# A change to a kernel

A Trainium2 kernel in raw Bass. Each change is traced through the code before it is run; then its result is given, and at the end why.

## The inputs

From the reference program:

~~~python
D_MODEL = 1024
BATCH = 1
SEQ = 256
DEPTH = 1
DEC_BATCH = 1
DEC_SEQ = 2048
PAST_LEN = 256
GRID_W = 64
GLA_HEADS = 4
GLA_DK = 64
GLA_DV = 128
GLA_LOWRANK = 16
GLA_GATE_NORM = 16.0
GLA_CHUNK = 64
ATT_HEADS = 8
ATT_KV_HEADS = 2
HEAD_DIM = 64
ROPE_AXIS_DIM = HEAD_DIM // 2
ROPE_THETA = 10000.0
Q_BLOCK = 128
D_FF = -(-8 * D_MODEL // (3 * 256)) * 256
N_MOD = 6
EPS = 1e-6
SPLIT_SIZES = (GLA_HEADS * GLA_DK, GLA_HEADS * GLA_DK, GLA_HEADS * GLA_DV, GLA_HEADS * GLA_DV,
               2 * GLA_LOWRANK, ATT_HEADS * HEAD_DIM, ATT_KV_HEADS * HEAD_DIM, ATT_KV_HEADS * HEAD_DIM)
D_IN_PROJ = sum(SPLIT_SIZES)
D_MIX = GLA_HEADS * GLA_DV + ATT_HEADS * HEAD_DIM
kernel_name = 'hybrid_gla_gqa_prefix_dit_step'
F32 = jnp.float32
_drawn_inputs = setup_inputs
def setup_inputs(seed: int = 0) -> dict:
    key = jax.random.key(seed)
    ks = jax.random.split(key, 24)
    nrm = jax.random.normal
    D = D_MODEL
    return {
        'x_prompt': nrm(ks[0], (BATCH, SEQ, D), F32),
        'x_sample': nrm(ks[1], (DEC_BATCH, DEC_SEQ, D), F32),
        'cache_k': nrm(ks[2], (DEC_BATCH, DEPTH, PAST_LEN, ATT_KV_HEADS, HEAD_DIM), F32),
        'cache_v': nrm(ks[3], (DEC_BATCH, DEPTH, PAST_LEN, ATT_KV_HEADS, HEAD_DIM), F32),
        'state_gla_fwd': nrm(ks[4], (DEC_BATCH, DEPTH, GLA_HEADS, GLA_DK, GLA_DV), F32),
        'state_gla_bwd': nrm(ks[5], (DEC_BATCH, DEPTH, GLA_HEADS, GLA_DK, GLA_DV), F32),
        'c': nrm(ks[6], (DEC_BATCH, D), F32),
        'c_ctx': nrm(ks[7], (D,), F32),
        'ada_w': nrm(ks[8], (DEPTH, D, N_MOD * D), F32) * D ** -0.5,
        'ada_b': nrm(ks[9], (DEPTH, N_MOD * D), F32) * 0.02,
        'norm1_g': 1.0 + 0.02 * nrm(ks[10], (DEPTH, D), F32),
        'norm2_g': 1.0 + 0.02 * nrm(ks[11], (DEPTH, D), F32),
        'w_in': nrm(ks[12], (DEPTH, D, D_IN_PROJ), F32) * D ** -0.5,
        'w_gk2': nrm(ks[13], (DEPTH, 2, GLA_LOWRANK, GLA_HEADS * GLA_DK), F32) * GLA_LOWRANK ** -0.5,
        'b_gk2': nrm(ks[14], (DEPTH, 2, GLA_HEADS * GLA_DK), F32) * 0.1,
        'gla_norm_g': 1.0 + 0.02 * nrm(ks[15], (DEPTH, GLA_DV), F32),
        'q_norm_g': 1.0 + 0.02 * nrm(ks[16], (DEPTH, HEAD_DIM), F32),
        'k_norm_g': 1.0 + 0.02 * nrm(ks[17], (DEPTH, HEAD_DIM), F32),
        'w_out': nrm(ks[18], (DEPTH, D_MIX, D), F32) * D_MIX ** -0.5,
        'w_ffn1': nrm(ks[19], (DEPTH, D, D_FF), F32) * D ** -0.5,
        'w_ffn3': nrm(ks[20], (DEPTH, D, D_FF), F32) * D ** -0.5,
        'w_ffn2': nrm(ks[21], (DEPTH, D_FF, D), F32) * D_FF ** -0.5,
        'final_g': 1.0 + 0.02 * nrm(ks[22], (D,), F32),
    }
def setup_inputs(seed=0):
    import zlib
    import numpy as np
    out = dict(_drawn_inputs(seed))
    spreads = {}
    factors = {'cache_k': 8.0,
     'cache_v': 8.0,
     'state_gla_fwd': 42.384,
     'state_gla_bwd': 41.289,
     'norm1_g': 3.301,
     'norm2_g': 12.319,
     'gla_norm_g': 7.974,
     'q_norm_g': 8.0,
     'k_norm_g': 8.142,
     'final_g': 7.956}
    for name, (base, spread) in spreads.items():
        noise = np.random.default_rng([zlib.crc32(name.encode()), seed]).standard_normal(out[name].shape)
        drawn = base * np.exp(spread * noise) if base else spread * noise
        out[name] = __import__('jax').numpy.asarray(drawn.astype(out[name].dtype))
    for name, factor in factors.items():
        out[name] = (out[name] * factor).astype(out[name].dtype)
    return out
~~~

## The kernel

This version passes the check below. Parts that the changes do not touch are left out, as marked.

~~~python
from contextlib import ExitStack
import numpy as np
import concourse.bass as bass
from concourse import mybir
F32 = mybir.dt.float32
F32R = mybir.dt.float32r
U32 = mybir.dt.uint32
ALU = mybir.AluOpType
ACT = mybir.ActivationFunctionType
AX = mybir.AxisListType
P = 128
D_MODEL = 1024
# ... lines 13 to 20 left out
DK = 64
# ... lines 22 to 25 left out
HD = 64
# ... lines 27 to 31 left out
CH = 64
# ... lines 33 to 37 left out
def wait(eng, sem, value):
    if not (isinstance(value, int) and value <= 0):
        eng.wait_ge(sem, value)
# ... lines 41 to 66 left out
class Phase:
# ... lines 68 to 72 left out
    def semaphores(self, names):
        new = [self.nc.alloc_semaphore(name=f"{self.name}_{n}") for n in names.split()]
        self.handles += new
        return new
# ... lines 77 to 79 left out
    def sb(self, name, shape, dt=F32):
        return self.stack.enter_context(self.nc.sbuf_tensor(f"{self.name}_{name}", shape, dt))
    def ps(self, name, cols=512):
        return self.stack.enter_context(self.nc.psum_tensor(f"{self.name}_{name}", [P, cols], F32))
def modulation(nc, g):
    NCH = N_MOD * D_MODEL // 512
    with ExitStack() as stack:
        ph = Phase(nc, stack, "mod")
        s = ph.s
        (s.rows, s.w0, s.w1, s.silu, s.tr, s.cT, s.acc, s.bias, s.out, s.back, s.mtr, s.mT, s.done) = ph.semaphores(
# ... lines 90 to 104 left out
        with nc.Block() as block:
            @block.sync
            def _(sp):
                sp.dma_start(g.ident[:, :], g.d_ident).then_inc(s.rows, 16)
                sp.dma_start(crow[0:KC, :], g.c.rearrange("a (k p) -> (a k) p", p=P)).then_inc(s.rows, 16)
                sp.dma_start(crow[KC:2 * KC, :], g.c_ctx.rearrange("(k p) -> k p", p=P)).then_inc(s.rows, 16)
                sp.dma_start(nrow[0:KC, :], g.norm1_g.rearrange("l (k p) -> (l k) p", p=P)).then_inc(s.rows, 16)
                sp.dma_start(nrow[KC:2 * KC, :], g.norm2_g.rearrange("l (k p) -> (l k) p", p=P)).then_inc(s.rows, 16)
                for r in range(2):
                    sp.dma_start(adab[r:r + 1, :], g.ada_b).then_inc(s.rows, 16)
                for n in range(2):
                    sp.dma_start(aw[:, n], ada_w[:, :, n * 512:(n + 1) * 512]).then_inc(s.w[n], 16)
                with sp.Fori(1, NCH // 2) as i:
                    for par in range(2):
                        sp.wait_ge(s.acc, i * 2 + (par - 1))
# ... lines 120 to 125 left out
            def _(act):
                act.wait_ge(s.rows, 16 * 7)
                act.activation(srow[:, :], crow[:, :], ACT.Silu).then_inc(s.silu, 1)
            @block.tensor
            def _(pe):
# ... lines 131 to 134 left out
                def chunk(n, half, par):
# ... lines 136 to 139 left out
                    last.then_inc(s.acc, 1)
# ... lines 141 to 148 left out
            def _(dve):
# ... lines 150 to 153 left out
                with dve.Fori(0, NCH // 2) as i:
                    for par in range(2):
                        dve.wait_ge(s.acc, i * 2 + (par + 1))
# ... lines 157 to 168 left out
class Front:
    def __init__(self, ph, s, g, norm, used):
        self.s, self.g, self.norm, self.used = s, g, norm, used
        (s.x0, s.x1, s.sq, s.ms, s.rstd, s.xn, s.tr, s.hT, s.hi, s.split) = ph.semaphores("x0 x1 sq ms rstd xn tr hT hi split")
# ... lines 173 to 178 left out
        self.hi = ph.sb("hi", [P, 2, KC, P], F32R)
        self.lo = ph.sb("lo", [P, 2, KC, P], F32R)
# ... lines 181 to 191 left out
    def normalise(self, dve, T):
        t, half, par = T
        dve.wait_ge(self.s.sq, t + 1)
        dve.tensor_scalar(self.ms[:, par, :], self.ss[:, par, :], 1.0 / D_MODEL, EPS, ALU.mult, ALU.add).then_inc(self.s.ms, 1)
        dve.wait_ge(self.s.rstd, t + 1)
        dve.tensor_scalar(self.x[:, par, :], self.x[:, par, :], self.rstd[:, par, :], None, ALU.mult).then_inc(self.s.xn, 1)
    def root(self, pool, T):
        t, half, par = T
        pool.wait_ge(self.s.ms, t + 1)
        pool.tensor_tensor(self.rstd[:, par, :], self.ms[:, par, :], self.g.neg_half[:, 0:1], ALU.pow).then_inc(self.s.rstd, 1)
# ... lines 202 to 217 left out
    def split(self, dve, T):
# ... lines 219 to 221 left out
        dve.tensor_copy(self.hi[:, par], self.hT[:, :, :]).then_inc(self.s.hi, 1)
        dve.wait_ge(self.s.hi, t + 1)
        dve.tensor_tensor(self.lo[:, par], self.hT[:, :, :], self.hi[:, par].bitcast(F32), ALU.subtract).then_inc(self.s.split, 1)
def load_split_weights(ph, s, w_dram, n_k, cols, w_hi, w_lo, stage):
    (s.w0, s.w1, s.w_hi, s.w_lo) = ph.semaphores("w0 w1 w_hi w_lo")
# ... lines 227 to 230 left out
    def act_part(act):
        for k in range(n_k):
            act.wait_ge([s.w0, s.w1][k % 2], 16 * (k // 2 + 1))
            act.activation(w_hi[:, k, :], stage[:, k % 2, 0:cols], ACT.Copy).then_inc(s.w_hi, 1)
# ... lines 235 to 247 left out
def attention_projection(nc, g):
    NH = AH + KVH
    with ExitStack() as stack:
        ph = Phase(nc, stack, "qkv")
        s = ph.s
        (s.gain, s.gmul, s.rope0, s.rope1, s.mq, s.mkv, s.eq, s.ekv, s.psq, s.ssh, s.msh, s.rsh, s.cs, s.qn, s.m1, s.m2,
         s.rot, s.hq, s.lo_q, s.hk, s.lo_k, s.vhi, s.vlo, s.ptr, s.eptr, s.eptk, s.qout0, s.qout1, s.cache) = ph.semaphores(
# ... lines 255 to 282 left out
        with nc.Block() as block:
            @block.sync
            def _(sp):
                q_g, k_g = g.q_norm_g, g.k_norm_g
                half = HD // 4
                with nc.allow_non_contiguous_dma(reason="gains"):
                    for n, gg in enumerate((q_g, k_g)):
                        sp.dma_start(gsrc[:, 2 * n, :], gg.to_broadcast([P, HD])).then_inc(s.gain, 16)
                        for a in range(2):
                            for h in range(2):
                                src = gg[:, (2 * a + 1 - h) * half:(2 * a + 2 - h) * half].to_broadcast([P, half])
# ... lines 294 to 315 left out
            def _(act):
                w_act(act)
                def step(U):
# ... lines 319 to 322 left out
                    if T := U.at(3):
# ... lines 324 to 326 left out
                        act.activation(qkv[:, par, 0:NQ], p_q[par][:, :], ACT.Copy).then_inc(s.eq, 1)
                        act.wait_ge(s.mkv, t + 1)
                        act.activation(qkv[:, par, NQ:D_ATT], p_kv[:, 0:D_ATT - NQ], ACT.Copy).then_inc(s.ekv, 1)
# ... lines 330 to 333 left out
                    if T := U.at(4):
                        t, hf, par = T
                        act.wait_ge(s.ptr, t + 1)
                        if isinstance(t, int) and t < 2:
# ... lines 338 to 340 left out
                        act.activation(qT[:, par], p_t[:, 0:AH * P].rearrange("p (h q) -> p h q", h=AH), ACT.Copy).then_inc(s.eptr, 1)
                        kt = key_tile(t)
                        col = kt * P
                        act.activation(g.keysT[:, :, :, bass.ds(col, P)],
                                       p_t[:, AH * P:(AH + 4) * P].rearrange("p (g a q) -> p g a q", g=KVH, a=2), ACT.Copy).then_inc(s.eptk, 1)
# ... lines 346 to 348 left out
            def _(dve):
                constant_parts(dve, khl)
                dve.wait_ge(s.gain, 16 * 10)
                for n in range(2):
                    dve.tensor_scalar(gain[:, n, 0:AH, :], bc(gsrc[:, n, :], 1, AH), HD ** -0.5, None, ALU.mult)
# ... lines 354 to 356 left out
                def step(U):
# ... lines 358 to 361 left out
                    if T := U.at(3):
# ... lines 363 to 366 left out
                        dve.tensor_scalar(msh[:, :], ssh[:, :], 1.0 / HD, EPS, ALU.mult, ALU.add).then_inc(s.msh, 1)
# ... lines 368 to 373 left out
                        dve.tensor_tensor(qn[:, :, :], qkv[:, par, 0:NH * HD].rearrange("p (h d) -> p h d", d=HD),
                                          bc(rsh[:, :], 2, HD), ALU.mult).then_inc(s.qn, 1)
# ... lines 376 to 379 left out
                        dve.tensor_tensor(m1[:, :, :], qn[:, :, :], cs[:, 0], ALU.mult).then_inc(s.m1, 1)
# ... lines 381 to 393 left out
            def _(pool):
                pool.wait_ge(s.gmul, 1)
                def step(U):
                    if T := U.at(0):
                        fr.root(pool, T)
                    if T := U.at(3):
# ... lines 400 to 403 left out
                        pool.tensor_tensor(cs[:, 0], gain[:, 0], bc(rope[:, par, 0, :], 1, NH), ALU.mult)
                        pool.tensor_tensor(cs[:, 1], gain[:, 1], bc(rope[:, par, 1, :], 1, NH), ALU.mult).then_inc(s.cs, 1)
                        pool.wait_ge(s.msh, t + 1)
                        pool.tensor_tensor(rsh[:, :], msh[:, :], g.neg_half[:, 0:NH], ALU.pow).then_inc(s.rsh, 1)
# ... lines 408 to 411 left out
                        for e in range(2):
                            last = pool.tensor_tensor(v5[0][:, :, e, :], v5[1][:, :, 1 - e, :], v5[2][:, :, e, :], ALU.mult)
# ... lines 414 to 416 left out
            def _(pe):
                pe.wait_ge(s.w_lo, KC)
                def step(U):
                    if T := U.at(1):
                        fr.transpose(pe, T)
                    if T := U.at(2):
# ... lines 423 to 425 left out
                        for k in range(KC):
                            last = split_product(pe, p_q[par][:, :], ((fr.hi[:, par, k], fr.lo[:, par, k]),
# ... lines 428 to 430 left out
                        for k in range(KC):
                            last = split_product(pe, p_kv[:, 0:D_ATT - NQ], ((fr.hi[:, par, k], fr.lo[:, par, k]),
# ... lines 433 to 442 left out
                        for n in range(4):
                            last = pe.transpose(p_t[:, (AH + n) * P:(AH + n + 1) * P],
                                                khl[:, n // 2, 2 * (n % 2):2 * (n % 2) + 2, :].rearrange("p a d -> p (a d)").bitcast(F32),
                                                g.ident[:, :])
                        last.then_inc(s.ptr, 1)
                steps(pe, 4, step)
def attention(nc, g):
    G4 = AH // KVH
    NKT = (T_LAT + PAST) // P
    NKC = T_CTX // P
    NS = NKT // 2
    ROW = 4 * P
    SLOTS_P = 6
    FULL = T_LAT // ROW
    N_PIECES = G4 * FULL + G4 // 2
    PLAN = [0, 2, 2, 3, 3, 3, 3, 2, 0]
    L_UNITS = 2 * N_LAT
    U_UNITS = 2 * NT
    with ExitStack() as stack:
# ... lines 462 to 469 stand in the diff
        ckp = ph.sb("ckp", [P, 2, KVH, 4, HD], F32R)
        qa = ph.sb("qa", [P, 2, ROW], F32R)
        qb = ph.sb("qb", [P, 2, ROW], F32R)
        mx = ph.sb("mx", [P, 2, G4, FULL + 1])
        wm = ph.sb("wm", [P, 2, G4, P], F32R)
        prob = ph.sb("prob", [P, SLOTS_P, 2 * ROW])
        thi = ph.sb("thi", [P, SLOTS_P, 2 * ROW], F32R)
# ... lines 477 to 484 stand in the diff
        p_r = [ph.ps("p_r0"), ph.ps("p_r1")]
        p_o = [ph.ps("p_o0"), ph.ps("p_o1")]
        def unit(n, qt, kv):
            u = Names()
            u.n, u.qt, u.kv = n, qt, kv
            if isinstance(n, int) and n >= L_UNITS:
                m = n - L_UNITS
                u.nds, u.kt0, u.pieces = NKC // 2, NKT, G4 // 2
                u.g0, u.p0, u.a0 = L_UNITS * NS + m, L_UNITS * N_PIECES + m * u.pieces, L_UNITS * (2 * NS - 1) + m
                u.step_no = [L_UNITS * NS + m]
            else:
                u.nds, u.kt0, u.pieces = NS, 0, N_PIECES
                u.g0, u.p0, u.a0 = n * NS, n * N_PIECES, n * (2 * NS - 1)
                u.step_no = [kv * NS + j for j in range(NS)]
            return u
        def of(n):
            return unit(n, n // 2, n % 2)
        class Walk:
            def __init__(self, e=None):
                self.index, self.fin, self.out, self.done, self.ring = 1, None, None, [None, None, None], [None, None]
                if e is not None:
                    b = unit(e.n - 1, e.qt - 1, 1)
                    self.index, self.done = 0, [(b, NS - 3), (b, NS - 2), (b, NS - 1)]
                    self.ring = [(s.mx, e.p0 + N_PIECES), (s.aux, e.n + 1)]
            def item(self, sem, count):
                bank, before = self.index % 2, self.ring[0]
                self.index += 1
                self.ring = [self.ring[1], (sem, count)]
                return p_r[bank], before
            def pieces(self, v, i0, n):
                return [(v, i, self.item(s.mx, v.p0 + (i + 1))) for i in range(i0, i0 + n)]
            def step(self, e, j, v, i0, n, turn):
                S = Names()
                S.now = (e, j) if e is not None else None
                S.low, S.val, S.fin, S.out = self.done[1], self.done[0], None, self.out
# ... lines 520 to 526 stand in the diff
                self.done = [self.done[1], self.done[2], S.now]
                return S
            def unit_steps(self, e, v):
                i0 = 0
                for j in range(e.nds):
                    n = 0
                    if v is not None:
                        n = min(PLAN[j], v.pieces - i0) if e.nds > 1 else v.pieces
                    yield self.step(e, j, v, i0, n, v is not None and j == e.nds - 1)
                    i0 += n
        def schedule(eng, step):
            w = Walk()
            step(w.step(None, 0, of(0), 0, N_PIECES, True))
            for n in range(2):
                for S in w.unit_steps(of(n), of(n + 1)):
                    step(S)
            with eng.Fori(1, N_LAT - 1) as qt:
                e = unit(qt * 2, qt, 0)
                w = Walk(e)
                m = unit(qt * 2 + 1, qt, 1)
                for S in w.unit_steps(e, m):
                    step(S)
                for S in w.unit_steps(m, unit(qt * 2 + 2, qt + 1, 0)):
# ... lines 550 to 556 left out
        with nc.Block() as block:
            @block.sync
            def _(sp):
                for t in range(2):
                    sp.dma_start(ckr[:, t].rearrange("p g d -> p (g d)"), g.cache_k[t * P:(t + 1) * P, :]).then_inc(s.ck, 16)
                    sp.dma_start(cvr[:, t].rearrange("p g d -> p (g d)"), g.cache_v[t * P:(t + 1) * P, :]).then_inc(s.cv, 16)
                def load(v):
                    src = g.qT_tile(v.qt)[:, v.kv * ROW:(v.kv + 1) * ROW]
                    sp.dma_start(qa[:, v.kv, :].bitcast(F32), src).then_inc(s.q[v.kv], 16)
                    sp.dma_start(qb[0:HD, v.kv, :].bitcast(F32), src[0:HD, :]).then_inc(s.q[v.kv], 16)
                def step(S):
                    if S.now is None:
                        if S.turn:
                            load(S.turn[0])
                        return
                    e, j = S.now
                    if j == 0 and not (isinstance(e.n, int) and e.n == U_UNITS - 1):
                        wait(sp, s.st, e.g0)
                        n = e.n + 1
                        load(unit(n, e.qt + e.kv, 1 - e.kv))
                schedule(sp, step)
            @block.gpsimd
            def _(pool):
                def step(S):
                    if S.now:
                        e, j = S.now
                        sl = e.step_no[j] % SLOTS_P
                        before = e.a0 + 2 * j - 1
                        pool.wait_ge(s.ex, e.g0 + (j + 1))
                        a, b = prob[:, sl, 0:ROW], prob[:, sl, ROW:2 * ROW]
                        if j == 0:
                            wait(pool, s.ls, e.n - 1)
                            pool.tensor_tensor(acc[:, e.kv, :], a, b, ALU.add).then_inc(s.acc, 1)
                        else:
                            pool.wait_ge(s.acc, before)
                            pool.tensor_tensor(acc[:, e.kv, :], acc[:, e.kv, :], a, ALU.add).then_inc(s.acc, 1)
                            pool.wait_ge(s.acc, before + 1)
# ... lines 594 to 599 stand in the diff
                for kv in range(KVH):
                    pool.wait_ge(s.out[kv], 16 * NT)
            @block.tensor
            def _(pe):
                pe.wait_ge(s.ckl, 1)
                for t in range(2):
                    for n in range(4):
                        last = pe.transpose(p_s[0][:, (t * 4 + n) * P:(t * 4 + n + 1) * P],
                                            ckp[:, t, n // 2, 2 * (n % 2):2 * (n % 2) + 2, :].rearrange("p a d -> p (a d)").bitcast(F32),
                                            g.ident[:, :])
                last.then_inc(s.ctr, 1)
                pe.wait_ge(s.cte, 2)
                def piece(v, i, item):
                    bank, before = item
                    if i == 0:
                        pe.wait_ge(s.q[v.kv], v.qt * 32 + 32)
                    if before:
                        pe.wait_ge(*before)
                    if v.nds > 1 and i < G4 * FULL:
                        h, c = i // FULL, i % FULL
                        pe.matmul(bank[:, :], qa[:, v.kv, h * P:(h + 1) * P], g.keysT[:, v.kv, 0, c * ROW:(c + 1) * ROW],
                                  start=True, stop=True).then_inc(s.piece, 1)
                    else:
                        h0 = 2 * (i - G4 * FULL if v.nds > 1 else i)
                        k0 = (v.kt0 + 2 * (v.nds - 1)) * P
                        for n in range(2):
                            last = pe.matmul(bank[:, n * 2 * P:(n + 1) * 2 * P], qa[:, v.kv, (h0 + n) * P:(h0 + n + 1) * P],
                                             g.keysT[:, v.kv, 0, k0:k0 + 2 * P], start=True, stop=True)
                        last.then_inc(s.piece, 1)
                def step(S):
                    for v, i, item in S.early:
                        piece(v, i, item)
                    if S.turn:
                        v, (bank, before) = S.turn
                        pe.wait_ge(s.nm, v.n + 1)
                        pe.wait_ge(*before)
                        for h in range(G4):
                            last = pe.transpose(bank[:, h * P:(h + 1) * P], wm[:, v.kv, h, :].bitcast(F32), g.ident[:, :])
                        last.then_inc(s.turn, 1)
                    if S.now:
                        e, j = S.now
                        if j == 0:
                            pe.wait_ge(s.aux, e.n + 1)
                            pe.wait_ge(s.q[e.kv], e.qt * 32 + 32)
                        wait(pe, s.ex, e.g0 + (j - 1))
                        bank = p_s[e.step_no[j] % 2]
                        for i in range(2):
                            kt = slice((e.kt0 + 2 * j + i) * P, (e.kt0 + 2 * j + i + 1) * P)
                            pe.matmul(bank[:, i * ROW:(i + 1) * ROW], g.keysT[:, e.kv, 0, kt], qa[:, e.kv, :], start=True, stop=False)
                            last = pe.matmul(bank[:, i * ROW:(i + 1) * ROW], g.keysT[:, e.kv, 1, kt], qb[:, e.kv, :], start=False, stop=True)
                        last.then_inc(s.st, 1)
                    if S.fin:
                        b, (bank, before) = S.fin
                        pe.wait_ge(s.acc, b.a0 + (2 * b.nds - 1))
                        pe.wait_ge(*before)
                        pe.matmul(bank[:, :], ones[:, :], acc[:, b.kv, :], start=True, stop=True).then_inc(s.ls, 1)
                    pieces = list(S.max)
                    if S.val:
                        b, j = S.val
                        pe.wait_ge(s.lo, b.g0 + (j + 1))
                        if j == 0:
                            wait(pe, s.osum, b.n - 1)
                        sl = b.step_no[j] % SLOTS_P
                        for i in range(2):
                            v = g.vals[:, (b.kt0 + 2 * j + i) * KVH + b.kv, :]
                            cols = slice(i * ROW, (i + 1) * ROW)
                            pe.matmul(p_o[b.kv][:, :], v, thi[:, sl, cols], start=j == 0 and i == 0, stop=False)
                            last = pe.matmul(p_o[b.kv][:, :], v, tlo[:, sl, cols], start=False, stop=j == b.nds - 1 and i == 1)
                            if i == 1:
                                last.then_inc(s.pv, 1)
                            if pieces:
                                piece(*pieces.pop(0))
                    for p in pieces:
                        piece(*p)
                schedule(pe, step)
            @block.scalar
            def _(act):
                act.wait_ge(s.ctr, 1)
                for t in range(2):
                    act.activation(g.keysT[:, :, :, (N_LAT + t) * P:(N_LAT + t + 1) * P],
                                   p_s[0][:, t * 512:(t + 1) * 512].rearrange("p (g a q) -> p g a q", g=KVH, a=2), ACT.Copy).then_inc(s.cte, 1)
                def step(S):
                    if S.turn:
                        v, (bank, _) = S.turn
# ... lines 684 to 689 stand in the diff
                        act.wait_ge(s.st, e.g0 + (j + 1))
                        wait(act, s.lo, e.g0 + (j - SLOTS_P + 1))
                        if j >= SLOTS_P:
                            act.wait_ge(s.acc, e.a0 + (2 * (j - SLOTS_P) + 1))
                        elif e.nds > 1:
                            wait(act, s.acc, e.a0 + 2 * (j - SLOTS_P + 1))
                        else:
                            act.wait_ge(s.acc, e.a0)
                        act.activation(prob[:, sl, :], p_s[e.step_no[j] % 2][:, :], ACT.Exp).then_inc(s.ex, 1)
                        act.wait_ge(s.ex, e.g0 + (j + 1))
# ... lines 700 to 712 stand in the diff
                    constant_parts(dve, ckp[:, t])
                dve.wait_ge(s.cv, 32)
                for t in range(2):
                    v_here = g.vals[:, (N_LAT + t) * KVH:(N_LAT + t + 1) * KVH, :]
                    dve.tensor_copy(v_here[:, :, 0:HD], cvr[:, t]).then_inc(s.ckh, 1)
                dve.wait_ge(s.ck, 32)
                for t in range(2):
                    dve.tensor_copy(ckp[:, t, :, 0:2, :], bc(ckr[:, t], 2, 2)).then_inc(s.ckh, 1)
                dve.wait_ge(s.ckh, 4)
                for t in range(2):
                    v_here = g.vals[:, (N_LAT + t) * KVH:(N_LAT + t + 1) * KVH, :]
                    dve.tensor_tensor(v_here[:, :, HD:2 * HD], cvr[:, t], v_here[:, :, 0:HD].bitcast(F32), ALU.subtract)
                    last = dve.tensor_tensor(ckp[:, t, :, 2, :], ckr[:, t], ckp[:, t, :, 0, :].bitcast(F32), ALU.subtract)
                last.then_inc(s.ckl, 1)
                dve.wait_ge(s.zero, 1)
                def piece(v, i, item):
                    bank = item[0]
                    if i == 0:
                        wait(dve, s.nm, v.n - 1)
                    dve.wait_ge(s.piece, v.p0 + (i + 1))
                    if v.nds > 1 and i < G4 * FULL:
                        h, c = i // FULL, i % FULL
                        dve.tensor_reduce(mx[:, v.kv, h, c:c + 1], bank[:, :], AX.X, ALU.max).then_inc(s.mx, 1)
                    else:
                        h0 = 2 * (i - G4 * FULL if v.nds > 1 else i)
                        dve.tensor_reduce(mx[:, v.kv, h0:h0 + 2, FULL], bank[:, :].rearrange("p (h k) -> p h k", h=2), AX.X, ALU.max).then_inc(s.mx, 1)
                    if i == v.pieces - 1:
                        dve.wait_ge(s.mx, v.p0 + v.pieces)
                        wait(dve, s.turn, v.n - 1)
                        parts = mx[:, v.kv, :, :] if v.nds > 1 else mx[:, v.kv, :, FULL:FULL + 1]
                        dve.tensor_reduce(wm[:, v.kv, :, HD], parts, AX.X, ALU.max).then_inc(s.nm, 1)
                def step(S):
                    for p in S.early:
                        piece(*p)
                    if S.low:
                        b, j = S.low
# ... lines 749 to 756 stand in the diff
                        sv = osb[:, :].rearrange("p (n e q) -> p n e q", e=2, q=P)
# ... lines 758 to 778 stand in the diff
def gla_projection(nc, g):
    NB = 4
    BW = D_GLA // NB
    with ExitStack() as stack:
        ph = Phase(nc, stack, "gp")
        s = ph.s
        (s.b0, s.b1, s.b2, s.b3, s.e0, s.e1, s.e2, s.e3, s.o0, s.o1) = ph.semaphores(
            "b0 b1 b2 b3 e0 e1 e2 e3 o0 o1")
        b, e, o = [s.b0, s.b1, s.b2, s.b3], [s.e0, s.e1, s.e2, s.e3], [s.o0, s.o1]
        fr = Front(ph, s, g, 0, b[NB - 1])
        w_hi = ph.sb("w_hi", [P, KC, D_GLA], F32R)
        w_lo = ph.sb("w_lo", [P, KC, D_GLA], F32R)
        stage = ph.sb("stage", [P, 2, D_GLA])
        out = ph.sb("out", [P, 2, D_GLA])
        p_b = [ph.ps(f"p_b{j}") for j in range(NB)]
        w_sp, w_act, w_dve = load_split_weights(ph, s, g.w_in[0, :, 0:D_GLA], KC, D_GLA, w_hi, w_lo, stage)
        def evacuate(eng, copy, T, banks):
            t, hf, par = T
            for j in banks:
                eng.wait_ge(b[j], t + 1)
                if not (isinstance(t, int) and t < 2):
                    eng.wait_ge(o[par], hf * 16)
                copy(out[:, par, j * BW:(j + 1) * BW], p_b[j][:, 0:BW]).then_inc(e[j], 1)
        with nc.Block() as block:
# ... lines 803 to 817 left out
            def _(act):
                w_act(act)
                def step(U):
# ... lines 821 to 824 left out
                    if T := U.at(2):
                        evacuate(act, lambda a, c: act.activation(a, c, ACT.Copy), T, (0, 2))
# ... lines 827 to 845 left out
            def _(pe):
                pe.wait_ge(s.w_lo, KC)
                def step(U):
                    if T := U.at(1):
                        fr.transpose(pe, T)
                    if T := U.at(2):
                        t, hf, par = T
                        pe.wait_ge(s.split, t + 1)
                        for j in range(NB):
                            wait(pe, e[j], t)
                            for k in range(KC):
                                last = split_product(pe, p_b[j][:, 0:BW], ((fr.hi[:, par, k], fr.lo[:, par, k]),
# ... lines 858 to 863 left out
def gla_states(nc, g):
    NG = 2 * GH * DK
    with ExitStack() as stack:
        ph = Phase(nc, stack, "gs")
        s = ph.s
        (s.const, s.wgz, s.in0, s.in1, s.v0, s.v1, s.lrp, s.lrT, s.gk, s.ab, s.ex1, s.ln, s.mn, s.gate, s.cum, s.dec,
         s.e1, s.e2, s.e3, s.edec, s.qs, s.qt, s.kt, s.ke, s.tq, s.tk, s.u, s.etq, s.etk, s.scan, s.ub, s.out0, s.out1,
         s.init, s.z, s.back, s.fin) = ph.semaphores(
            "const wgz in0 in1 v0 v1 lrp lrT gk ab ex1 ln mn gate cum dec e1 e2 e3 edec qs qt kt ke tq tk u etq etk scan ub out0 out1 init z back fin")
        s.inp, s.vin, s.out = [s.in0, s.in1], [s.v0, s.v1], [s.out0, s.out1]
# ... lines 874 to 887 left out
        qt = ph.sb("qt", [P, GH, 2, DK])
# ... lines 889 to 900 left out
        with nc.Block() as block:
            @block.sync
            def _(sp):
# ... lines 904 to 929 left out
                sp.wait_ge(s.out0, 16 * (NT // 2))
                sp.wait_ge(s.out1, 16 * (NT // 2))
                sp.wait_ge(s.back, 1)
                for n, (out, idx) in enumerate(((g.new_f, slot_of(T_CTX // CH, True)), (g.new_b, slot_of(-1, True)))):
                    sp.dma_start(out.rearrange("h k v -> k h v"), g.states[n * DK:(n + 1) * DK, idx]).then_inc(s.fin, 16)
                sp.wait_ge(s.fin, 32)
            @block.gpsimd
            def _(pool):
                pool.memset(wg[:, :, :, :], 0.0).then_inc(s.wgz, 1)
                def step(U):
                    if T := U.at(2):
# ... lines 941 to 943 left out
                        pool.tensor_tensor(ke[:, :, :, :], bc(qk[:, par, GH * DK:V0].rearrange("p (h d) -> p h d", h=GH), 2, 2),
                                           e3[:, :, :, :], ALU.mult).then_inc(s.ke, 1)
                steps(pool, 4, step)
            @block.tensor
            def _(pe):
                pe.wait_ge(s.const, 16 * 6)
                def step(U):
# ... lines 951 to 974 left out
                    if T := U.at(3):
                        t, hf, par = T
                        pe.wait_ge(s.qt, t + 1)
                        wait(pe, s.etq, t)
                        for h in range(GH):
                            last = pe.transpose(p_q[:, h * P:(h + 1) * P], qt[:, h].rearrange("p r d -> p (r d)"), g.ident[:, :])
# ... lines 981 to 990 left out
                        for c in range(2):
                            rows = slice(c * CH, (c + 1) * CH)
                            for h in range(GH):
                                last = pe.matmul(p_u[c][:, h * DV:(h + 1) * DV], ke[rows, h].rearrange("p r d -> p (r d)"),
                                                 vin[rows, par, h * DV:(h + 1) * DV], start=True, stop=True)
# ... lines 996 to 998 left out
            def _(act):
                def step(U):
# ... lines 1001 to 1021 left out
                    if T := U.at(3):
                        t, hf, par = T
                        act.wait_ge(s.tq, t + 1)
                        if not (isinstance(t, int) and t < 2):
                            act.wait_ge(s.out[par], hf * 16)
                        act.activation(qkT[:, par, :, 0, :], p_q[:, :].rearrange("p (h q) -> p h q", h=GH), ACT.Copy).then_inc(s.etq, 1)
                        act.wait_ge(s.tk, t + 1)
                        act.activation(qkT[:, par, :, 1, :], p_k[:, :].rearrange("p (h q) -> p h q", h=GH), ACT.Copy).then_inc(s.etk, 1)
# ... lines 1030 to 1040 left out
            def _(dve):
# ... lines 1042 to 1047 left out
                def step(U):
# ... lines 1049 to 1053 left out
                    if T := U.at(2):
                        t, hf, par = T
                        dve.tensor_scalar(qs[:, :, :], qk[:, par, 0:GH * DK].rearrange("p (h d) -> p h d", h=GH), DK ** -0.5, None,
                                          ALU.mult).then_inc(s.qs, 1)
# ... lines 1058 to 1060 left out
                        dve.tensor_tensor(qt[:, :, :, :], bc(qs[:, :, :], 2, 2), e1[:, :, :, :], ALU.mult).then_inc(s.qt, 1)
                        dve.wait_ge(s.e2, t + 1)
                        wait(dve, s.tk, t)
                        dve.tensor_tensor(kt[:, :, :, :], bc(qk[:, par, GH * DK:V0].rearrange("p (h d) -> p h d", h=GH), 2, 2),
                                          e2[:, :, :, :], ALU.mult).then_inc(s.kt, 1)
# ... lines 1066 to 1071 left out
                    if T := U.at(3):
# ... lines 1073 to 1077 left out
                        for c in range(2):
# ... lines 1079 to 1082 left out
                            for h in range(GH):
                                idx = slot_of(chunk + c, ctx)
                                state = lambda i: g.states[0:DK, bass.ds(i, 1), h, :].rearrange("p o v -> p (o v)")
                                dve.scalar_tensor_tensor(state(idx + 1), state(idx), g.decay[0:DK, h, bass.ds(2 * t + c, 1)],
                                                         p_u[c][0:DK, h * DV:(h + 1) * DV], ALU.mult, ALU.add).then_inc(s.scan, 1)
# ... lines 1088 to 1108 left out
def gla_outputs(nc, g):
    with ExitStack() as stack:
        ph = Phase(nc, stack, "go")
        s = ph.s
        (s.const, s.z0, s.qk0, s.qk1, s.vo0, s.vo1, s.af, s.abk, s.mf, s.mb, s.o, s.sq, s.ss, s.ms, s.rs, s.on, s.sg,
         s.gg, s.mix, s.tr, s.et, s.st0, s.st1) = ph.semaphores(
            "const z0 qk0 qk1 vo0 vo1 af abk mf mb o sq ss ms rs on sg gg mix tr et st0 st1")
        s.qk, s.vo, s.st = [s.qk0, s.qk1], [s.vo0, s.vo1], [s.st0, s.st1]
# ... lines 1117 to 1127 left out
        on = ph.sb("on", [P, GH, DV])
# ... lines 1129 to 1134 left out
        p_o = [ph.ps("p_o0"), ph.ps("p_o1")]
        p_m = ph.ps("p_m")
        V0 = 2 * GH * DK
        with nc.Block() as block:
            @block.sync
            def _(sp):
                sp.dma_start(mask[:, :, :], g.d_mask).then_inc(s.const, 16)
                sp.dma_start(gg_[:, :], g.gla_norm_g.to_broadcast([P, DV])).then_inc(s.const, 16)
                sp.wait_ge(s.z0, 1)
                def step(U):
                    if T := U.at(3):
                        t, hf, par = T
                        sp.wait_ge(s.et, t + 1)
                        sp.dma_start(g.mix_tile(t)[:, 0:GH * P], mT[:, par, :]).then_inc(s.st[par], 16)
# ... lines 1149 to 1158 left out
                for par in range(2):
                    sp.wait_ge(s.st[par], 16 * (NT // 2))
            @block.gpsimd
            def _(pool):
                pool.wait_ge(s.const, 32)
                def step(U):
                    if T := U.at(1):
# ... lines 1166 to 1168 left out
                        pool.tensor_tensor(gg[:, :, :], sg[:, :, :], bc(gg_[:, :], 1, GH), ALU.mult).then_inc(s.gg, 1)
                        pool.wait_ge(s.ms, t + 1)
                        pool.tensor_tensor(rs[:, :], ms[:, :], g.neg_half[:, 0:GH], ALU.pow).then_inc(s.rs, 1)
                steps(pool, 3, step)
            @block.tensor
            def _(pe):
                def step(U):
                    if T := U.at(1):
# ... lines 1177 to 1179 left out
                        for r, (bank, done, free) in enumerate(((p_f, s.af, s.mf), (p_b, s.abk, s.mb))):
                            wait(pe, free, t)
                            rows = slice(r * DK, (r + 1) * DK)
# ... lines 1183 to 1210 left out
            def _(act):
                def step(U):
                    if T := U.at(1):
# ... lines 1214 to 1219 left out
                        act.activation(sq[:, :, :].rearrange("p h v -> p (h v)"), p_o[par][:, :], ACT.Square).then_inc(s.sq, 1)
                    if T := U.at(2):
                        t, hf, par = T
                        act.wait_ge(s.tr, t + 1)
                        if not (isinstance(t, int) and t < 2):
                            act.wait_ge(s.st[par], hf * 16)
                        act.activation(mT[:, par, :], p_m[:, :], ACT.Copy).then_inc(s.et, 1)
                steps(act, 3, step)
            @block.vector
            def _(dve):
                dve.memset(qp[:, :, :, 1:3, :], 0.0).then_inc(s.z0, 1)
                dve.wait_ge(s.const, 32)
                def step(U):
                    if T := U.at(1):
# ... lines 1234 to 1242 left out
                        dve.tensor_scalar(ms[:, :], ss[:, :], 1.0 / DV, EPS, ALU.mult, ALU.add).then_inc(s.ms, 1)
                        dve.wait_ge(s.rs, t + 1)
                        dve.tensor_tensor(on[:, :, :], p_o[par][:, :].rearrange("p (h v) -> p h v", h=GH), bc(rs[:, :], 2, DV),
                                          ALU.mult).then_inc(s.on, 1)
# ... lines 1247 to 1249 left out
                        dve.tensor_tensor(mix[:, :, :], on[:, :, :], gg[:, :, :], ALU.mult).then_inc(s.mix, 1)
                steps(dve, 3, step)
def output_projection(nc, g):
    with ExitStack() as stack:
        ph = Phase(nc, stack, "op")
        s = ph.s
        (s.gates, s.m0, s.m1, s.x0, s.x1, s.mhi, s.mlo, s.y0, s.y1, s.g0, s.g1, s.r, s.xs0, s.xs1, s.sq, s.ms, s.rstd,
         s.xn, s.tr, s.hT, s.hs0, s.hs1) = ph.semaphores(
# ... lines 1258 to 1278 left out
        with nc.Block() as block:
            @block.sync
            def _(sp):
                for c in range(2):
                    sp.dma_start(gate[:, c, :], g.mod_d[c:c + 1, 2 * D_MODEL:3 * D_MODEL].to_broadcast([P, D_MODEL])).then_inc(s.gates, 16)
# ... lines 1284 to 1299 left out
            def _(pool):
                def step(U):
                    if T := U.at(2):
                        t, hf, par = T
                        pool.wait_ge(s.ms, t + 1)
                        pool.tensor_tensor(rstd[:, :], ms[:, :], g.neg_half[:, 0:1], ALU.pow).then_inc(s.rstd, 1)
# ... lines 1306 to 1335 left out
            def _(act):
                w_act(act)
                def step(U):
                    if T := U.at(0):
# ... lines 1340 to 1342 left out
                        act.activation(mhi[:, par], m[:, par], ACT.Copy).then_inc(s.mhi, 1)
# ... lines 1344 to 1360 left out
            def _(dve):
                w_dve(dve)
                dve.wait_ge(s.gates, 32)
                def step(U):
# ... lines 1365 to 1368 left out
                    if T := U.at(2):
                        t, hf, par = T
                        c = cond_of(t)
                        for n in range(2):
                            dve.wait_ge(s.y[n], t + 1)
                            cols = slice(n * 512, (n + 1) * 512)
                            dve.tensor_tensor(y[:, cols], p_y[par][n][:, :], gate[:, c, cols], ALU.mult).then_inc(s.gt[n], 1)
# ... lines 1376 to 1382 left out
                        dve.tensor_scalar(ms[:, :], ss[:, :], 1.0 / D_MODEL, EPS, ALU.mult, ALU.add).then_inc(s.ms, 1)
                        dve.wait_ge(s.rstd, t + 1)
                        wait(dve, s.tr, t)
                        dve.tensor_scalar(xn[:, :], x1[:, par, :], rstd[:, :], None, ALU.mult).then_inc(s.xn, 1)
                steps(dve, 4, step)
def feed_forward(nc, g):
# ... lines 1389 to 1395 left out
    with ExitStack() as stack:
        ph = Phase(nc, stack, "ff")
        s = ph.s
        (s.w0, s.w1, s.w_hi, s.w_lo, s.h0, s.h1, s.h_hi, s.h_lo, s.fing, s.x, s.a, s.used, s.silu, s.mul, s.ghi, s.glo,
         s.y, s.gt, s.res, s.sq, s.ms, s.rs, s.fin, s.out) = ph.semaphores(
# ... lines 1401 to 1418 left out
        bank = [ph.ps(f"p{j}") for j in range(8)]
# ... lines 1420 to 1440 left out
        with nc.Block() as block:
            @block.sync
            def _(sp):
# ... lines 1444 to 1448 left out
                def body(b):
                    def up(f, par, item, pair):
                        wait(sp, s.w_lo, item - 1)
# ... lines 1452 to 1454 left out
                    def down(i, n, k0, k1, par, item, pair):
                        wait(sp, s.w_lo, item - 1)
# ... lines 1457 to 1467 left out
            def _(pool):
                pool.dma_start(fing[:, :], g.final_g.rearrange("(a n) -> a n", a=1).to_broadcast([P, D_MODEL])).then_inc(s.fing, 16)
                def body(b):
# ... lines 1471 to 1474 left out
                    for t in range(nt):
                        pool.wait_ge(s.ms, b * BTT + (t + 1))
                        pool.tensor_tensor(rs[:, t:t + 1], ms[:, t:t + 1], g.neg_half[:, 0:1], ALU.pow).then_inc(s.rs, 1)
                    for t in range(nt):
                        pool.wait_ge(s.fin, b * BTT + (t + 1))
# ... lines 1480 to 1483 left out
            def _(pe):
                def body(b):
                    bt = width(b)
                    nt = bt // P
                    def up(f, par, item, pair):
                        pe.wait_ge(s.w_lo, item + 1)
# ... lines 1490 to 1499 left out
                    def down(i, n, k0, k1, par, item, pair):
                        pe.wait_ge(s.w_lo, item + 1)
# ... lines 1502 to 1516 left out
            def weights_high(act, par, item, pair, cols):
                act.wait_ge(s.w[par], pair * 32 + 32)
                wait(act, s.used, item - 1)
                act.activation(whi[:, par, 0:cols], ws[:, par, 0:cols], ACT.Copy).then_inc(s.w_hi, 1)
            def weights_low(dve, par, item, pair, cols):
                dve.wait_ge(s.w_hi, item + 1)
                dve.tensor_tensor(wlo[:, par, 0:cols], ws[:, par, 0:cols], whi[:, par, 0:cols].bitcast(F32), ALU.subtract).then_inc(s.w_lo, 1)
            @block.scalar
            def _(act):
                def h_high(b, k):
                    act.wait_ge([s.h0, s.h1][k % 2], b * (KC // 2 * 16) + (k // 2 + 1) * 16)
                    act.activation(hhi[:, k, 0:width(b)], hs[:, k % 2, 0:width(b)], ACT.Copy).then_inc(s.h_hi, 1)
# ... lines 1529 to 1535 left out
                def silu(b, f, par):
                    act.wait_ge(s.a, b * NF + (f + 1))
                    wait(act, s.glo, b * NF + (f - 1))
                    act.activation(sil[:, par, 0:width(b)], bank[2 * par][:, 0:width(b)], ACT.Silu).then_inc(s.silu, 1)
# ... lines 1540 to 1562 left out
            def _(dve):
# ... lines 1564 to 1568 left out
                def residual(b, n):
                    nt = width(b) // P
                    cols = slice(n * HN, (n + 1) * HN)
                    for t in range(nt):
# ... lines 1573 to 1578 left out
                        dve.tensor_tensor(tmp[:, :], bank[4 * (1 - n) + t][:, :], gate[:, cols], ALU.mult).then_inc(s.gt, 1)
                        dve.wait_ge(s.gt, done + 1)
                        dve.tensor_tensor(x1[:, t, cols], x1[:, t, cols], tmp[:, :], ALU.add).then_inc(s.res, 1)
                def final_norm(b):
                    for t in range(width(b) // P):
                        done = b * BTT + t
                        dve.wait_ge(s.sq, done + 1)
                        dve.tensor_scalar(ms[:, t:t + 1], ss[:, t:t + 1], 1.0 / D_MODEL, EPS, ALU.mult, ALU.add).then_inc(s.ms, 1)
                        dve.wait_ge(s.rs, done + 1)
                        dve.scalar_tensor_tensor(x1[:, t, :], x1[:, t, :], rs[:, t:t + 1], fing[:, :], ALU.mult, ALU.mult).then_inc(s.fin, 1)
                def gated(b, f, par):
# ... lines 1590 to 1592 left out
                    dve.tensor_tensor(sil[:, par, 0:bt], sil[:, par, 0:bt], bank[2 * par + 1][:, 0:bt], ALU.mult).then_inc(s.mul, 1)
                    dve.wait_ge(s.mul, b * NF + (f + 1))
                    hi = ghi[:, bass.ds(f, 1), 0:bt].rearrange("p o q -> p (o q)")
                    lo = glo[:, bass.ds(f, 1), 0:bt].rearrange("p o q -> p (o q)")
                    dve.tensor_copy(hi, sil[:, par, 0:bt]).then_inc(s.ghi, 1)
                    dve.wait_ge(s.ghi, b * NF + (f + 1))
                    dve.tensor_tensor(lo, sil[:, par, 0:bt], hi.bitcast(F32), ALU.subtract).then_inc(s.glo, 1)
# ... lines 1600 to 1685 left out
def _constants():
    j, i = np.meshgrid(np.arange(P), np.arange(P), indexing="ij")
    same = (i // CH) == (j // CH)
# ... lines 1689 to 1692 left out
    inv = (np.float32(10000.0) ** (-np.arange(0, 2 * half, 2, dtype=np.float32) / np.float32(2 * half))).astype(np.float32)
# ... lines 1694 to 1723 left out
~~~

## The check

Each version is built for the chip and then run in the instruction-level simulator with its race detector on. The run must end, and the outputs must be finite and agree with the reference within bounds. A version can fail by a data race, a semaphore race, a deadlock, NaN or inf, wrong values, a read of memory that it has not written, or a refusal by the build. The simulator fills memory that was never written with NaN and refuses most reads of bytes that still belong to an earlier tile. The race detector takes semaphore waits and drains, with what follows from them, as order. Queue order serves between TensorE's matmuls and transposes, except in the row-tile case below; on another engine it does not order a compute instruction's write after an earlier compute instruction's read, whatever the distance. It also counts as data races, when nothing orders them, two engines on one PSUM bank and 32-partition quadrant, reads included; two matmuls from different row tiles of one tiling mode into one bank and quadrant; and two Pool instructions in which different Q7 cores both read or both write the same 16 partitions, the cores being counted from each operand's start partition. A wait on an engine's compute instruction covers its earlier compute instructions. Most reads of SBUF or PSUM bytes last written under another tensor's name are refused, padding included.

## Change 1, to the kernel above

~~~diff
--- before.py
+++ after.py
@@ -462,8 +462,8 @@
         ph = Phase(nc, stack, "att")
         s = ph.s
         (s.zero, s.ck, s.cv, s.ckh, s.ckl, s.ctr, s.cte, s.q0, s.q1, s.piece, s.mx, s.nm, s.turn, s.aux, s.st, s.ex, s.hi, s.lo,
-         s.pv, s.acc, s.ls, s.inv, s.osb, s.osum, s.oo, s.out0, s.out1) = ph.semaphores(
-            "zero ck cv ckh ckl ctr cte q0 q1 piece mx nm turn aux st ex hi lo pv acc ls inv osb osum oo out0 out1")
+         s.pv, s.acc, s.ls, s.lsb, s.inv, s.osb, s.osum, s.oo, s.out0, s.out1) = ph.semaphores(
+            "zero ck cv ckh ckl ctr cte q0 q1 piece mx nm turn aux st ex hi lo pv acc ls lsb inv osb osum oo out0 out1")
         s.q, s.out = [s.q0, s.q1], [s.out0, s.out1]
         ckr = ph.sb("ckr", [P, 2, KVH, HD])
         cvr = ph.sb("cvr", [P, 2, KVH, HD])
@@ -477,8 +477,10 @@
         tlo = ph.sb("tlo", [P, SLOTS_P, 2 * ROW], F32R)
         acc = ph.sb("acc", [P, 2, ROW])
         ones = ph.sb("ones", [P, P])
+        osb = ph.sb("osb", [HD, ROW])
         inv = ph.sb("inv", [P, 2, P])
-        osb = ph.sb("osb", [HD, ROW])
+        neg_one = ph.sb("neg_one", [P, 1, 1])
+        lsb = ph.sb("lsb", [P, ROW])
         osum = ph.sb("osum", [P, 2, P])
         oo = ph.sb("oo", [P, 2, 2 * P])
         p_s = [ph.ps("p_s0", 2 * ROW), ph.ps("p_s1", 2 * ROW)]
@@ -520,7 +522,7 @@
                 S.early = self.pieces(v, i0, n) if n and (e is None or e.nds == 1) else []
                 S.turn = (v, self.item(s.aux, v.n + 1)) if turn else None
                 if self.fin is not None:
-                    S.fin = (self.fin, self.item(s.inv, self.fin.n + 1))
+                    S.fin = (self.fin, self.item(s.lsb, self.fin.n + 1))
                 S.max = self.pieces(v, i0, n) if n and not S.early else []
                 self.out = self.fin
                 self.fin = S.val[0] if S.val is not None and S.val[1] == S.val[0].nds - 1 else None
@@ -594,6 +596,19 @@
                             pool.tensor_tensor(acc[:, e.kv, :], acc[:, e.kv, :], b, ALU.add).then_inc(s.acc, 1)
                     if S.out:
                         b = S.out
+                        pool.wait_ge(s.lsb, b.n + 1)
+                        wait(pool, s.oo, b.n)
+                        for e in range(2):
+                            rows = slice(e * HD, (e + 1) * HD)
+                            last = pool.tensor_tensor(inv[rows, :, :], lsb[rows, :].rearrange("p (n e q) -> p n e q", e=2, q=P)[:, :, e, :],
+                                                      neg_one[rows, :, :].to_broadcast([HD, 2, P]), ALU.pow)
+                        last.then_inc(s.inv, 1)
+                        pool.wait_ge(s.osum, b.n + 1)
+                        pool.wait_ge(s.inv, b.n + 1)
+                        if not (isinstance(b.qt, int) and b.qt == 0):
+                            pool.wait_ge(s.out[b.kv], b.qt * 16)
+                        last = pool.tensor_tensor(oo[:, b.kv, :].rearrange("p (n q) -> p n q", n=2), osum[:, :, :], inv[:, :, :], ALU.mult)
+                        last.then_inc(s.oo, 1)
                         pool.wait_ge(s.oo, b.n + 1)
                         pool.dma_start(g.mix_tile(b.qt)[:, (4 + 2 * b.kv) * P:(6 + 2 * b.kv) * P], oo[:, b.kv, :]).then_inc(s.out[b.kv], 16)
                 schedule(pool, step)
@@ -684,6 +699,11 @@
                         act.wait_ge(s.turn, v.n + 1)
                         wait(act, s.st, v.g0 - (NS if v.nds > 1 else 1))
                         act.activation(qb[HD:P, v.kv, :], bank[HD:P, :], ACT.Copy).then_inc(s.aux, 1)
+                    if S.fin:
+                        b = S.fin[0]
+                        act.wait_ge(s.pv, b.g0 + b.nds)
+                        wait(act, s.osum, b.n)
+                        act.activation(osb[:, :], p_o[b.kv][HD:P, :], ACT.Copy).then_inc(s.osb, 1)
                     if S.now:
                         e, j = S.now
                         sl = e.step_no[j] % SLOTS_P
@@ -700,13 +720,14 @@
                         wait(act, s.pv, e.g0 + (j - SLOTS_P + 1))
                         act.activation(thi[:, sl, :], prob[:, sl, :], ACT.Copy).then_inc(s.hi, 1)
                     if S.fin:
-                        b = S.fin[0]
-                        act.wait_ge(s.pv, b.g0 + b.nds)
-                        wait(act, s.osum, b.n)
-                        act.activation(osb[:, :], p_o[b.kv][HD:P, :], ACT.Copy).then_inc(s.osb, 1)
+                        b, (bank, _) = S.fin
+                        act.wait_ge(s.ls, b.n + 1)
+                        wait(act, s.oo, b.n)
+                        act.activation(lsb[:, :], bank[:, :], ACT.Copy).then_inc(s.lsb, 1)
                 schedule(act, step)
             @block.vector
             def _(dve):
+                dve.memset(neg_one[:, :, :], -1.0)
                 dve.memset(ones[:, :], 1.0)
                 dve.memset(wm[:, :, :, :].bitcast(F32), 0.0).then_inc(s.zero, 1)
                 for t in range(2):
@@ -749,8 +770,8 @@
                         sl = b.step_no[j] % SLOTS_P
                         dve.wait_ge(s.hi, b.g0 + (j + 1))
                         dve.tensor_tensor(tlo[:, sl, :], prob[:, sl, :], thi[:, sl, :].bitcast(F32), ALU.subtract).then_inc(s.lo, 1)
-                    if S.out:
-                        b = S.out
+                    if S.fin:
+                        b = S.fin[0]
                         dve.wait_ge(s.osb, b.n + 1)
                         wait(dve, s.oo, b.n)
                         ov = p_o[b.kv][0:HD, :].rearrange("p (n e q) -> p n e q", e=2, q=P)
@@ -758,21 +779,6 @@
                         for e in range(2):
                             last = dve.tensor_tensor(osum[e * HD:(e + 1) * HD, :, :], ov[:, :, e, :], sv[:, :, e, :], ALU.add)
                         last.then_inc(s.osum, 1)
-                        dve.wait_ge(s.osum, b.n + 1)
-                        dve.wait_ge(s.inv, b.n + 1)
-                        if not (isinstance(b.qt, int) and b.qt == 0):
-                            dve.wait_ge(s.out[b.kv], b.qt * 16)
-                        dve.tensor_tensor(oo[:, b.kv, :], osum[:, :, :].rearrange("p n q -> p (n q)"),
-                                          inv[:, :, :].rearrange("p n q -> p (n q)"), ALU.mult).then_inc(s.oo, 1)
-                    if S.fin:
-                        b, (bank, _) = S.fin
-                        dve.wait_ge(s.ls, b.n + 1)
-                        wait(dve, s.oo, b.n)
-                        lv = bank[:, :].rearrange("p (n e q) -> p n e q", e=2, q=P)
-                        for e in range(2):
-                            rows = slice(e * HD, (e + 1) * HD)
-                            last = dve.reciprocal(inv[rows, :, :], lv[rows, :, e, :])
-                        last.then_inc(s.inv, 1)
                     for p in S.max:
                         piece(*p)
                 schedule(dve, step)
~~~

### Trace

1. The hunks, in order.
- Semaphores: `s.lsb` is added.
- Buffers: `osb` moves; `neg_one` [P,1,1] and `lsb` [P,ROW] are new.
- `Walk.step`: the ring item of `S.fin` releases its `p_r` bank on `s.lsb`, no longer on `s.inv`.
- Pool, `S.out`: two `pow` instructions write `inv[rows]` from `lsb` and `neg_one`; the product into `oo` moves here from DVE.
- ACT: the `osb` copy out of `p_o` moves ahead of `S.now`.
- ACT: a new copy of the `p_r` bank into `lsb` at the end of the step.
- DVE: a memset of `neg_one`.
- DVE: the `osum` add moves from `S.out` to `S.fin`.
- DVE: the `oo` product and the reciprocal are removed with their waits.

2. Legality and space. Pool reads `lsb`, `neg_one`, `osum`, `inv`, all in SBUF, so it has no PSUM operand. ACT copies PSUM into fp32 SBUF. `lsb` adds 2 KiB per partition; the total depends on buffers declared in lines left out and cannot be formed.

3. The schedule. NKT = 2304/128 = 18, NS = 9. `done` is three deep, so `S.val` lags `S.now` by three steps. Step (u, 8) becomes `S.val` at step (u+1, 2), `S.fin` for u comes at (u+1, 3) and `S.out` at (u+1, 4). Across the `Fori` boundary `Walk(e)` starts with `fin` and `out` empty, which matches this timing, and its ring holds `s.mx` and `s.aux` items, which are unchanged.

4. Is `neg_one` written before Pool reads it? The memset carries no increment, but the later `wm` memset raises `s.zero`, and DVE does `dve.wait_ge(s.zero, 1)`. A wait on an engine's compute instruction covers its earlier compute instructions. For unit 0 Pool waits `s.lsb` >= 1; ACT raises it after `s.ls` >= 1; PE raises that after `wait_ge(*before)` and earlier `s.nm` waits on DVE instructions that follow the `s.zero` wait. The chain orders the write first.

5. The `p_r` bank of `S.fin`. PE writes it and raises `s.ls`. ACT waits `s.ls` >= b.n+1, reads it, raises `s.lsb` to b.n+1. The item two places later takes the same bank and waits `(s.lsb, b.n+1)`. For b.n = 0 the count is 1, for b.n = 5 it is 6. ACT is now the only reader of that bank content, so the release is on the right semaphore.

6. Reuse of `lsb` and `inv`. ACT's write for unit n waits `s.oo` >= n. Pool's product for n-1 raised it after `pool.wait_ge(s.inv, b.n + 1)`, which covers both pows that read `lsb`. The pow writing `inv` for n waits `wait(pool, s.oo, b.n)`, so the previous product has read `inv`. Both reuses are closed by `s.oo`.

7. `osb`, `osum`, `p_o`. ACT waits `s.pv` >= b.g0+b.nds (9 for unit 0) and `s.osum` >= n before overwriting `osb`. DVE waits `s.osb` >= n+1, so ACT and DVE are not on `p_o` together, and `s.oo` >= n protects `osum`. PE's next `start` on `p_o[b.kv]` is for unit n+2 and waits `s.osum` >= n+1. The product waits `s.osum`, `s.inv` and `s.out[kv]` >= 16·qt, the same three waits DVE had.

8. Can the moved waits form a cycle? At step (1,3) ACT first waits `s.pv` >= 9, raised in PE's step (1,2), which needs `s.lo` from DVE step (1,1) and `s.hi` from ACT step (0,8). At the end of (1,3) ACT waits `s.ls` >= 1. PE's matmul needs `s.acc` >= 17, from Pool step (0,8), and its `before`, an `s.mx` piece of step (1,2). PE's first piece of (1,3) takes the other bank; the second waits `s.lsb` >= 1, which ACT gives after its Exp and `thi` copy. Those need `s.st`, raised earlier in PE's step, and older `s.pv`, `s.lo`, `s.acc` values. DVE at (1,3) waits `s.osb`, given at the start of ACT's step. Pool at (1,4) needs `s.lsb` and `s.osum` from (1,3). For unit 1, `s.oo` >= 1 comes from Pool step (1,4), nine steps earlier. In the tail, context units have nds = 1, so `S.fin` for n+1 and `S.out` for n share a step. ACT's `lsb` copy for n+1 waits `s.oo` >= n+1, which Pool raises in that step from `s.lsb` and `s.osum` of the step before. Every wait is met by earlier work. The closing steps of `schedule` are in lines 550 to 556, left out.

9. Values. The `ones` matmul leaves the same sums on all 128 partitions, so `lsb[rows]` with index e picks what `lv[rows, :, e, :]` picked. A power of -1 is the reciprocal; each sum contains a term near exp(0), so it is positive and finite. The shapes [64,2,128] agree on all three operands.

10. Neighbours on Pool. The two pows are issued back to back, and only the second carries an increment. For e = 0 all operands start at partition 0 and cover 0 to 63, which are cores 0 to 3. For e = 1 all start at 64 and cover 64 to 127. Counted from the operand's start partition, partitions 64 to 79 fall to core 0, 80 to 95 to core 1, and so on. The two pows touch disjoint partitions, so between themselves no 16 partitions are shared.

11. The e = 1 pow against full-height Pool instructions. In a 128-partition instruction partitions 64 to 79 fall to core 4. The check counts two unordered Pool instructions in which different cores both read, or both write, the same 16 partitions. The Trainium skill, GPSIMD Engine Reference, states that consecutive Pool instructions are no barrier between the cores. The product after the pow waits `s.inv` >= n+1, and the next step's adds come after `pool.wait_ge(s.oo, b.n + 1)`, so everything later is ordered.

12. The instruction before. In step (1,4) `S.now` ends with `pool.tensor_tensor(acc, acc, b, ALU.add).then_inc(s.acc, 1)`, j = 4, over all 128 partitions. The pows then wait only on `s.lsb` >= 1, raised by ACT in step (1,3), and `s.oo` >= 0, which is skipped. The chain behind `s.lsb` reaches `s.acc` only up to 17, for unit 0; this add raises `s.acc` to 17+9 = 26. Nothing waits for 26 before the pows. So core 4 reads and writes partitions 64 to 79 in the add while core 0 reads and writes partitions 64 to 79 in the e = 1 pow. The bytes differ (`acc`, `prob` against `inv`, `lsb`), but the rule is stated on partitions, not bytes.

13. Weighing. Steps 4 to 9 close the data hazards, the counts and the cycles. The open finding is step 12: the unordered pair of the last `acc` add and the pow starting at partition 64, met on every schedule at the first `S.out`, step (1,4). It rests on the rule counting partitions regardless of tensor; were it limited to shared bytes, the version would pass. The forecast is a data race on Pool.

Verdict before the run: it fails with a data race (chance of passing: 30 in 100).

### Result

The version failed with a data race.

~~~text
RaceCondition: Serialization hazard (Pool instruction with Q7 core 4 reading SBUF partitions 64-79 then Pool instruction with Q7 core 0 reading SBUF partitions 64-79): the earlier instruction is Pool instruction #139 and engine Pool is only synchronized with Pool instructions through #138 when the current instruction issues; two Q7 cores both reading, or both writing, the same 16 SBUF partitions at the same time can corrupt data and hang the Pool engine (seen on trn2 hardware). Make the Pool engine wait for the earlier instruction's completion before it issues the current one.
Earlier instruction:
I-2190 :  PL TensorTensor wait:S[att_acc]>=25 out=[dt.float32@att_acc_set+512:[[1024, 128], [1, 512]]] in=[dt.float32@att_acc_set+512:[[1024, 128], [1, 512]], dt.float32@att_prob_set+1536:[[6144, 128], [1, 512]]] op=AluOpType.add  update:S[att_acc]++1
Current instruction:
I-2193 :  PL TensorTensor out=[dt.float32@att_inv_set+16384:[[256, 64], [1, 256]]] in=[dt.float32@att_lsb_set+32896:[[512, 64], [256, 2], [1, 128]], dt.float32@att_neg_one_set+64:[[1, 64], [0, 2], [0, 128]]] op=AluOpType.pow  update:S[att_inv]++1
~~~

## Trying a fix

Step 12 found it. #139 is unit 1's j = 4 add, raising `s.acc` from 25 to 26; I-2193 is the e = 1 pow. Pool must wait for the newest add before any pow. A wait closing `S.now` also covers steps where `S.now` is absent.

~~~diff
--- before.py
+++ after.py
@@ -595,4 +595,5 @@
                             pool.wait_ge(s.acc, before + 1)
                             pool.tensor_tensor(acc[:, e.kv, :], acc[:, e.kv, :], b, ALU.add).then_inc(s.acc, 1)
+                        pool.wait_ge(s.acc, e.a0 + (2 * j + 1))
                     if S.out:
                         b = S.out
~~~

The count is `e.a0 + 1` after j = 0 and `e.a0 + 2j + 1` later: 17 + 9 = 26 for the reported add. Pool alone raises `s.acc`, and the add has already been issued, so the wait adds no cycle. The product and the DMA already stand behind `s.inv` and `s.oo`. No buffer grows. What remains is a fault in the tail or in the accuracy of `pow` that the first stop hid. Chance of passing: 88 in 100.

The patched version passed the check.

The run confirms that the closing wait suffices for the whole schedule, the steps built in left-out lines included; it was not run on a chip. The fault is cured, since each `pow` now issues after the newest add has completed. Given up is the overlap of that add with the next Pool work, which needed no such wait where a unit's first full-height add follows. The try's "before any pow" is stricter than the rule: only the `pow` that starts at partition 64 needs the wait, since the one at partition 0 gives each core the partitions it has in the add. The change keeps both `pow` instructions.

## Why change 1 failed

The deciding rule comes from the check and the message: two cores both reading, or both writing, the same 16 partitions, whatever the tensor. The same `acc` add stands in the kernel before the change, whose printed Pool compute in this phase is all full-height, so each core kept its own partitions.

The message reports corruption and hangs on trn2. The Trainium skill, GPSIMD Engine Reference, confirms that consecutive Pool instructions are no barrier. A chip was not run.

The trace in hindsight. Step 12 decided it, and it holds.

Step 8's remark "comes from Pool step (1,4), nine steps earlier" fits only Pool's own wait at (2,4). ACT and DVE wait for `s.oo` >= 1 in unit 1's `S.fin` at step (2,3), eight steps after (1,4). The wait is still met.

The result settles step 13's doubt: the rule counts partitions, not bytes.

Step 2 left the space total open and step 8's tail rested on the left-out end of `schedule`. The failing version built, and the patched version, with the same buffers and all the moved waits, ran to the end with values within bounds. No second fault showed.

To carry over. When work sliced by partition moves to Pool, check each instruction whose operands start above partition 0 against the neighbouring Pool instructions: without a wait on their completion, different cores can both read, or both write, the same 16 partitions even when the tensors differ.
